# A change to a kernel

A Trainium2 kernel in raw Bass. Each change is traced through the code before it is run; then its result is given, and at the end why.

## The inputs

From the reference program:

~~~python
D_MODEL = 1024
BATCH = 1
SEQ = 256
DEPTH = 2
GRID_W = 64
CTX_LEN = 256
CHUNK = 128
Q_BLOCK = 128
ROPE_THETA = 10000.0
EPS = 1e-6
A_GROUPS = 4
A_GROUP_DIM = 128
A_WIDTH = A_GROUPS * A_GROUP_DIM
B_HEADS = 4
B_KV_HEADS = 2
B_HEAD_DIM = 128
B_Q_WIDTH = B_HEADS * B_HEAD_DIM
B_KV_WIDTH = B_KV_HEADS * B_HEAD_DIM
AB_IN_WIDTH = 2 * A_WIDTH + B_Q_WIDTH + 2 * B_KV_WIDTH
AB_OUT_WIDTH = A_WIDTH + B_Q_WIDTH
C_HEADS = 8
C_Q_RANK = 384
C_KV_RANK = 256
C_NOPE = 128
C_ROPE = 64
C_V = 128
D_FF = 2816
N_EXPERTS = 8
TOP_K = 2
D_FF_EXPERT = 3584
kernel_name = 'hybrid_gmlp_gqa_mla_moe_diffusion_trunk'
_drawn_inputs = setup_inputs
def setup_inputs(seed: int = 0) -> dict:
    key = jax.random.key(seed)
    keys = iter(jax.random.split(key, 40))
    f32 = jnp.float32
    def normal(shape, scale):
        return jax.random.normal(next(keys), shape, f32) * scale
    def gain(shape):
        return 1.0 + normal(shape, 0.02)
    ne = (DEPTH + 1) // 2
    no = DEPTH // 2
    return {
        'x': normal((BATCH, SEQ, D_MODEL), 1.0),
        'c': normal((BATCH, D_MODEL), 1.0),
        'ctx': normal((BATCH, CTX_LEN, D_MODEL), 1.0),
        'c_ctx': normal((D_MODEL,), 1.0),
        'ada_w': normal((DEPTH, D_MODEL, 6 * D_MODEL), 0.5 * D_MODEL ** -0.5),
        'ada_b': normal((DEPTH, 6 * D_MODEL), 0.02),
        'g_pre_mix': gain((DEPTH, D_MODEL)),
        'g_post_mix': gain((DEPTH, D_MODEL)),
        'g_pre_ffn': gain((DEPTH, D_MODEL)),
        'g_post_ffn': gain((DEPTH, D_MODEL)),
        'ab_w_in': normal((ne, D_MODEL, AB_IN_WIDTH), D_MODEL ** -0.5),
        'a_norm_g': gain((ne, A_WIDTH)),
        'a_ws': normal((ne, A_GROUPS, CHUNK, CHUNK), CHUNK ** -0.5),
        'a_bs': normal((ne, A_GROUPS, CHUNK), 0.02),
        'b_qnorm_g': gain((ne, B_HEAD_DIM)),
        'b_knorm_g': gain((ne, B_HEAD_DIM)),
        'ab_w_out': normal((ne, AB_OUT_WIDTH, D_MODEL), AB_OUT_WIDTH ** -0.5),
        'ffn_w_in': normal((ne, D_MODEL, 2 * D_FF), D_MODEL ** -0.5),
        'ffn_w_out': normal((ne, D_FF, D_MODEL), D_FF ** -0.5),
        'mla_w_dq': normal((no, D_MODEL, C_Q_RANK), D_MODEL ** -0.5),
        'mla_qnorm_g': gain((no, C_Q_RANK)),
        'mla_w_uq': normal((no, C_Q_RANK, C_HEADS * (C_NOPE + C_ROPE)), C_Q_RANK ** -0.5),
        'mla_w_dkv': normal((no, D_MODEL, C_KV_RANK + C_ROPE), D_MODEL ** -0.5),
        'mla_kvnorm_g': gain((no, C_KV_RANK)),
        'mla_w_ukv': normal((no, C_KV_RANK, C_HEADS * (C_NOPE + C_V)), C_KV_RANK ** -0.5),
        'mla_w_o': normal((no, C_HEADS * C_V, D_MODEL), (C_HEADS * C_V) ** -0.5),
        'moe_router': normal((no, D_MODEL, N_EXPERTS), D_MODEL ** -0.5),
        'moe_w_in': normal((no, N_EXPERTS, D_MODEL, 2 * D_FF_EXPERT), D_MODEL ** -0.5),
        'moe_w_out': normal((no, N_EXPERTS, D_FF_EXPERT, D_MODEL), D_FF_EXPERT ** -0.5),
    }
def setup_inputs(seed=0):
    import zlib
    import numpy as np
    out = dict(_drawn_inputs(seed))
    spreads = {}
    factors = {'g_pre_mix': 2.855,
     'g_post_mix': 2.866,
     'g_post_ffn': 5.996,
     'a_norm_g': 3.491,
     'a_bs': 3.044,
     'b_qnorm_g': 8.0,
     'b_knorm_g': 7.067,
     'mla_qnorm_g': 6.852,
     'mla_kvnorm_g': 3.679}
    for name, (base, spread) in spreads.items():
        noise = np.random.default_rng([zlib.crc32(name.encode()), seed]).standard_normal(out[name].shape)
        drawn = base * np.exp(spread * noise) if base else spread * noise
        out[name] = jnp.asarray(drawn.astype(out[name].dtype))
    for name, factor in factors.items():
        out[name] = (out[name] * factor).astype(out[name].dtype)
    return out
~~~

## The kernel

This version passes the check below. Parts that the changes do not touch are left out, as marked.

~~~python
from contextlib import ExitStack
import numpy as np
import concourse.bass as bass
from concourse import mybir
ALU = mybir.AluOpType
ACT = mybir.ActivationFunctionType
AXX = mybir.AxisListType.X
F32 = mybir.dt.float32
F32R = mybir.dt.float32r
BF16 = mybir.dt.bfloat16
I32 = mybir.dt.int32
U32 = mybir.dt.uint32
P = 128
# ... lines 14 to 18 left out
NB = NTOK // P
# ... lines 20 to 28 left out
UNIT = 2048
# ... lines 30 to 40 left out
FULLS = [sum(kind in "HX" for kind in KIND[:v]) for v in range(NE + 1)]
LIGHTS = [sum(kind in "XL" for kind in KIND[:v]) for v in range(NE + 1)]
# ... lines 43 to 61 left out
    for c in range(NCH):
        for js in (range(4), range(4, 6)):
            order += [(part, 6 * c + j) for part in range(2) for j in js]
    return order
PLACES = [(2 * p + part, idx) for p in range(PAIRS) for part, idx in pair_order()]
PLACES += [(2 * PAIRS + part, idx) for part, idx in last_order()]
PLACE = {unit: m for m, unit in enumerate(PLACES)}
FCHUNKS = [sum({"H": NW, "X": NCH, "L": 0}[kind] for kind in KIND[:v]) for v in range(NE + 1)]
LCHUNKS = [sum({"H": 0, "X": NCH, "L": NW}[kind] for kind in KIND[:v]) for v in range(NE + 1)]
N_ABIN = [0, 2, 4, 6]
N_ABOUT = 8
N_FIN = 12
N_FOUT = N_FIN + 22
# ... lines 75 to 84 stand in the diff
C_ID, C_TRI, C_IOTA = 0, 128, 256
C_CB, C_SB = 512, 768
C_CC, C_SC = 1024, 1152
C_EPS, C_I8 = 1280, 1281
C_D8 = 1289
C_IOL = 1298
C_N = 1426
def constants():
    k = np.zeros((P, C_N), np.float32)
    k[:, C_ID:C_ID + P] = np.eye(P)
    k[:, C_TRI:C_TRI + P] = np.triu(np.ones((P, P)), 1)
    k[:, C_IOTA:C_IOTA + P] = np.arange(P)
    k[:, C_IOTA + P:C_IOTA + 2 * P] = P + np.arange(P) % GROUP["X"]
# ... lines 98 to 114 left out
def trunk(nc, x, c, ctx, c_ctx, ada_w, ada_b, g_pre_mix, g_post_mix, g_pre_ffn, g_post_ffn,
# ... lines 116 to 119 left out
    with es:
# ... lines 121 to 136 left out
        K = sb("K", [P, C_N])
# ... lines 138 to 147 left out
        PS = es.enter_context(nc.psum_tensor("PS", [P, 8, 512], F32))
        gg_dram = nc.dram_tensor("gg_scratch", [6, D], F32).ap()
        ident = K[:, C_ID:C_ID + P]
# ... lines 151 to 155 left out
        unit_used = sem("unit_used")
# ... lines 157 to 159 left out
        def raw_free(sp, u, it=0):
            if u < RAW:
                return
            if u - RAW < len(ORDER) and ORDER[u - RAW] == "a":
                sp.wait_ge(ada_used, RAW_A.index(u - RAW) + 1)
            else:
                n = RAW_M.index(u - RAW) if u - RAW < len(ORDER) else u - RAW - N_ADA
# ... lines 167 to 212 left out
        def load_ada(sp, a):
            u = RAW_A[a]
            layer, g, k = a // 24, a // 8 % 3, a % 8
            raw_free(sp, u)
            sp.dma_start(raw[u % RAW][:, :], ada_w[layer, k * P:(k + 1) * P, g * UNIT:(g + 1) * UNIT]).then_inc(raw_loaded[u % RAW], 16)
        def split_high(act, n, ih=0, width=UNIT, src=None):
# ... lines 219 to 221 left out
            if n >= SPL:
                act.wait_ge(unit_used, n - SPL + 1 + ih * 6)
            act.activation(high[n % SPL][:, 0:width], buf[:, 0:width], ACT.Copy).then_inc(high_made, 1)
# ... lines 225 to 231 left out
        def vector_low(dve, n, ih=0, width=UNIT, src=None):
            split_low(dve, n, ih, 0 if makers(n) == 1 else width // 2, width, src)
# ... lines 234 to 253 left out
        qT = work[:, 8192:10240].rearrange("p (h t) -> p h t", h=4)
        kT = work[:, 10240:11264].rearrange("p (h t) -> p h t", h=2)
# ... lines 256 to 304 left out
        for name in """consts_loaded pack_loaded x_loaded mixc_loaded gg_loaded gg_stored
                rt_loaded rt_high rt_ready lt_copied logits_turned out_stored
                pack_turned vec_ready act_zeroed act_ready rows_copied cols_turned cols_taken cols_ready
                gate_cols gate_turned gate_rows ws_turned ws_ready dve_step
                gelu_made q_copied kv_copied gn_ms gn_root vn_ready mix_done gated cat_turned
                cat_high cat_low qk_turned qk_ready qn_ready kn_ready
# ... lines 311 to 321 left out
        DIAGS = [sum(p[0] for p in PRE[:i + 1]) for i in range(4)]
# ... lines 323 to 351 left out
        def pre_act_chunks(act, i):
            nb, layer, place = PRE[i]
            m, k0 = pre, KD * i
            def upper(k):
# ... lines 356 to 358 left out
                act.activation(ahk[:, k, 0:nb * P], SCR[k % 4][:, 0:nb * P], ACT.Copy).then_inc(m["high"], 1)
# ... lines 360 to 384 left out
        def pre_dve(dve, link):
# ... lines 386 to 389 left out
            for b in range(NB):
                dve.tensor_scalar(diag[:, b * P:(b + 1) * P], ident, sc[:, RSTD + b:RSTD + b + 1], None,
                                  ALU.mult).then_inc(pre["diag"], 1)
        def pre_dve_chunks(dve, i, between=None):
            nb, layer, place = PRE[i]
            m, k0 = pre, KD * i
            for k in range(KD):
# ... lines 397 to 400 left out
                if between and k == 1:
                    between()
# ... lines 403 to 423 left out
        def norm_act(act, i, y, ready, between=None):
# ... lines 425 to 432 left out
            for b in range(nb + 1):
                if b == nb - 1 and between:
                    between()
# ... lines 436 to 441 left out
        def y_ready(act, i, b, last):
            if b < RES[i][0] - 1:
                act.wait_ge(s["y_done"], YDONE[i] + b + 1)
            else:
                act.wait_ge(unit_used, last)
# ... lines 447 to 451 left out
        def norm_dve(dve, i, y, gate, link, between=None):
# ... lines 453 to 458 left out
            for b in range(nb + 1):
                if b == nb - 1 and between:
                    between()
# ... lines 462 to 472 left out
                        if b == 1 and nb > LB:
                            dve.wait_ge(s["resid_done"], RDONE[i] + 1)
                if b and i < 3:
                    norm(x_norm(i, b - 1), SS + b - 1, MS + b - 1, RSTD + b - 1)
                    dve.tensor_scalar(diag[:, (b - 1) * P:b * P], ident, sc[:, RSTD + b - 1:RSTD + b], None,
                                      ALU.mult).then_inc(pre["diag"], 1)
        def ps_rows(b):
            return PS[:, 2 * b:2 * b + 2, :].rearrange("p a n -> p (a n)")
        PB = [work[:, 4096:5120], XC[:, 0:1024]]
        PT = [[work[:, 6144:7168], work[:, 7168:8192]], [tmp[:, :], mixc[:, 0:1024]]]
        qrT = XC[:, 1024:2048].rearrange("p (h t) -> p h t", h=4)
        ATT = [dict(n=16, scale=HD ** -0.5), dict(n=16, scale=(HD + CROPE) ** -0.5)]
        MX, NBI, SUM, REC = 16, 32, 48, 64
# ... lines 486 to 492 stand in the diff
                k0, nk = att_keys(a, i)
                if i >= 2:
                    pe.wait_ge(m["exp"], i - 1)
                o = PS[:, i % 2, 0:nk]
                if a == 0:
                    h, t0 = (i // 2) % 4, (SEQ if i >= 8 else 0) + (i % 2) * P
                    last = pe.matmul(o, qT[:, h, t0:t0 + P], kT[:, h // 2, k0:k0 + nk], start=True, stop=True)
                else:
                    h, t0, r = i // 2, (i % 2) * P, 64 * ((i // 2) % 2)
                    pe.matmul(o, qnT[:, h, t0:t0 + P], knT[:, h, :], start=True, stop=False)
                    last = pe.matmul(o, qrT[r:r + 64, h // 2, t0:t0 + P], krT[r:r + 64, :], start=False, stop=True)
                last.then_inc(m["scored"], 1)
            def turn(i):
                k0, nk = att_keys(a, i)
                pe.wait_ge(m["p"], i + 1)
                if i >= 2:
                    pe.wait_ge(m["pt"], i - 1)
                for k in range(nk // P):
                    last = pe.transpose(PS[:, 2 + i % 2, k * P:(k + 1) * P],
                                        PB[a][:, (i % 2) * 512 + k * P:(i % 2) * 512 + (k + 1) * P], ident)
                last.then_inc(m["turned"], 1)
            def values(h):
                k0, nk = att_keys(a, 2 * h)
                pe.wait_ge(m["pt"], 2 * h + 2)
                if h >= 2:
                    pe.wait_ge(m["low"], h - 1)
                pt = PT[a][h % 2].rearrange("p (k q) -> p k q", k=4)
                for k in range(nk // P):
                    kb = k0 // P + k
                    v = KV[:, kb, 256 + ((h % 4) // 2) * P:256 + ((h % 4) // 2 + 1) * P] if a == 0 else V1[:, kb, h * P:(h + 1) * P]
                    last = pe.matmul(PS[:, 4 + h % 2, 0:256], v, pt[:, k, :], start=(k == 0), stop=(k == nk // P - 1))
                last.then_inc(m["o"], 1)
# ... lines 525 to 530 stand in the diff
                    values((i - 3) // 2)
        def att_out(a, h, t):
            if a == 0:
                return t[0][:, 4 + h % 4, (h // 4) * SEQ:(h // 4 + 1) * SEQ]
            return t[1][:, h, :]
        def att_act(act, a, between=None):
            m = att[a]
            n = ATT[a]["n"]
            def exp(i):
                nk = att_keys(a, i)[1]
                act.wait_ge(m["bias"], i + 1)
                if i >= 2:
                    act.wait_ge(m["turned"], i - 1)
# ... lines 544 to 546 left out
            def copy(i):
# ... lines 548 to 551 left out
                    act.wait_ge(m["o"], h - 1)
                pt = PT[a][h % 2].rearrange("p (k q) -> p k q", k=4)
                act.activation(pt[:, 0:nk // P, (i % 2) * P:(i % 2 + 1) * P],
                               PS[:, 2 + i % 2, 0:nk].rearrange("p (k q) -> p k q", q=P), ACT.Copy).then_inc(m["pt"], 1)
            def upper(h):
                act.wait_ge(m["o"], h + 1)
                act.activation(att_out(a, h, (ahk, och)), PS[:, 4 + h % 2, 0:256], ACT.Copy).then_inc(m["high"], 1)
            for i in range(n + 3):
                if i < n:
                    exp(i)
                if 2 <= i < n + 2:
                    copy(i - 2)
                if i >= 3 and (i - 3) % 2 == 1:
# ... lines 565 to 571 stand in the diff
                nk = att_keys(a, i)[1]
                dve.wait_ge(m["scored"], i + 1)
                link(dve.tensor_reduce(sc[:, MX + i:MX + i + 1], PS[:, i % 2, 0:nk], AXX, ALU.max))
                dve.tensor_scalar(sc[:, NBI + i:NBI + i + 1], sc[:, MX + i:MX + i + 1], -ATT[a]["scale"], None,
                                  ALU.mult).then_inc(m["bias"], 1)
            def norm(i):
                nk = att_keys(a, i)[1]
                dve.wait_ge(m["exp"], i + 1)
                link(dve.reciprocal(sc[:, REC + i:REC + i + 1], sc[:, SUM + i:SUM + i + 1]))
                p = PB[a][:, (i % 2) * 512:(i % 2) * 512 + nk]
                dve.tensor_scalar(p, p, sc[:, REC + i:REC + i + 1], None, ALU.mult).then_inc(m["p"], 1)
            def lower(h):
                dve.wait_ge(m["high"], h + 1)
                dve.tensor_tensor(att_out(a, h, (alk, ocl)), PS[:, 4 + h % 2, 0:256],
                                  att_out(a, h, (ahk, och)).bitcast(F32), ALU.subtract).then_inc(m["low"], 1)
            for i in range(n + 3):
                if i < n:
                    peak(i)
                if 1 <= i < n + 1:
# ... lines 591 to 596 stand in the diff
            dve.wait_ge(ada_used, 8 * (g + 1))
            if g:
                dve.wait_ge(s["cols_turned"], g)
            dve.tensor_copy(rows[g // 3], PS[:, bank, :]).then_inc(s["rows_copied"], 1)
        def cols_take(dve, g, bank):
            dve.wait_ge(s["cols_turned"], g + 1)
            t = PS[:, bank, :].rearrange("p (k q r) -> p q k r", k=4, q=4)
            dst = modall[:, g * 16:(g + 1) * 16, :].rearrange("p (q k) s -> p q k s", q=4)
            dve.tensor_copy(dst, t[:, :, :, 0:2]).then_inc(s["cols_taken"], 1)
        def rows_of(w):
            return w.rearrange("(k p) n -> p k n", p=P)
        abin, about = rows_of(ab_w_in[0]), rows_of(ab_w_out[0])
        fin, fout = rows_of(ffn_w_in[0]), rows_of(ffn_w_out[0])
# ... lines 610 to 637 left out
        def _(sp):
# ... lines 639 to 650 left out
                load_unit(sp, N_ABIN[ch] + kh, abin[:, 4 * kh:4 * kh + 4, ch * 512:(ch + 1) * 512])
            for a in range(8):
                load_ada(sp, a)
            abin_unit(0, 0)
            for a in range(8, 12):
                load_ada(sp, a)
            abin_unit(0, 1)
            for a in range(12, 16):
                load_ada(sp, a)
            for kh in range(2):
                abin_unit(1, kh)
                for a in range(4):
                    load_ada(sp, 16 + 4 * kh + a)
# ... lines 664 to 672 stand in the diff
                for _ in range(ADA_AFTER[2 * j] + ADA_AFTER[2 * j + 1]):
                    load_ada(sp, a)
                    a += 1
            for j in range(11):
                load_unit(sp, N_FOUT + j, fout[:, 2 * j:2 * j + 2, :])
            for j in range(13):
                load_unit(sp, N_MLA + j, mla_src(j))
            def wide_up(v, e, c):
                wi, rows = rows_of(moe_w_in[0, e]), 8 // WN[c]
                for gu in range(2):
                    for j in range(WN[c]):
                        expert_unit(sp, v, UPS[c] + gu * WN[c] + j,
                                    wi[:, rows * j:rows * j + rows, bass.ds(c * 1024 + gu * D_FFE, WIDTH[c])])
# ... lines 686 to 778 left out
        def _(act):
# ... lines 780 to 791 left out
            for k in range(KD):
                act.wait_ge(pre["turned"], k + 1)
                act.activation(XT[:, k, SEQ:], PS[:, 6 + k % 2, 0:SEQ], ACT.Copy).then_inc(s["xt_act"], 1)
# ... lines 795 to 797 left out
            for ch in range(4):
                end = N_ABIN[ch] + 2
                for n in range(ahead, min(end + 2, N_ABOUT)):
                    split_high(act, n)
                ahead = max(ahead, min(end + 2, N_ABOUT))
                if ch >= 2:
                    act.wait_ge(s["gn_ms"], ch - 1)
                    act.activation(sc[:, 96:112], sc[:, 96:112], ACT.Sqrt).then_inc(s["gn_root"], 1)
                act.wait_ge(unit_used, end)
                for b in range(NB):
                    src = PS[:, (ch % 2) * 4 + b, :]
                    if ch < 2:
                        act.activation((U, V)[ch][:, b, :], src, ACT.Gelu_apprx_tanh).then_inc(s["gelu_made"], 1)
                    else:
                        act.activation((Q, KV)[ch - 2][:, b, :], src, ACT.Copy).then_inc(s[("q_copied", "kv_copied")[ch - 2]], 1)
            def gates_out(i, n, bank):
                act.wait_ge(s["gate_turned"], i + 1)
                act.activation(grow[0:8 * n, :], PS[0:8 * n, bank, 0:P], ACT.Copy).then_inc(s["gate_rows"], 1)
                act.wait_ge(s["gate_rows"], i + 1)
# ... lines 817 to 823 stand in the diff
            act.wait_ge(s["gn_ms"], 3)
            act.activation(sc[:, 96:104], sc[:, 96:104], ACT.Sqrt).then_inc(s["gn_root"], 1)
            for g in range(4):
                act.wait_ge(s["cat_turned"], g + 1)
                act.activation(ahk[:, g, :], PS[:, 2 + g, :], ACT.Copy).then_inc(s["cat_high"], 1)
            for h in range(4, 6):
                qk_move(h)
            att_act(act, 0, lambda j: split_high(act, N_ABOUT + j))
            act.wait_ge(att[0]["o"], 8)
            act.wait_ge(s["gg_stored"], 16)
            act.dma_start(GG, gg_dram[0:2].partition_broadcast(P)).then_inc(s["gg_loaded"], 16)
            split_high(act, N_ABOUT + 3)
            split_high(act, N_FIN)
            norm_act(act, 0, ps_rows, lambda b: y_ready(act, 0, b, N_ABOUT + 4), lambda: split_high(act, N_FIN + 1))
            split_high(act, N_FIN + 2)
            pre_act_chunks(act, 1)
            def ffn_silu(f):
                if f % 2 == 0:
                    act.wait_ge(s["g_done"], f // 2 + 1)
                else:
                    act.wait_ge(unit_used, N_FIN + f)
# ... lines 845 to 851 left out
            act.wait_ge(unit_used, N_FOUT)
            def hidden_high(f):
                act.wait_ge(s["hid_made"], f + 1)
                act.activation(fh[:, f % 4, :], HID[:, f, :], ACT.Copy).then_inc(s["fd_high"], 1)
# ... lines 856 to 858 left out
            for d in range(9):
                act.wait_ge(unit_used, N_FOUT + d + 1)
# ... lines 861 to 871 left out
            act.wait_ge(unit_used, N_MLA + 2)
            for b in range(2):
                act.activation(cqn[:, b, :], PS[:, b, 0:CQ], ACT.Copy).then_inc(s["c_copied"], 1)
            for j in (4, 5):
                split_high(act, N_MLA + j, 0, MLA_W[j])
            act.wait_ge(unit_used, N_MLA + 4)
            for b in range(NB):
                act.activation(ckvn[:, b, :], PS[:, 2 + b, 0:CKV], ACT.Copy).then_inc(s["c_copied"], 1)
                act.activation(kr2[:, b, 0:CROPE], PS[:, 2 + b, CKV:CKV + CROPE], ACT.Copy).then_inc(s["c_copied"], 1)
# ... lines 881 to 883 left out
            for k in range(5):
                act.wait_ge(s["c_scaled"], k + 1)
                dst = cqh[:, k, :] if k < 3 else ckh[:, k - 3, :]
                act.activation(dst, tmp[:, (k % 2) * 512:(k % 2) * 512 + (256 if k < 3 else 512)], ACT.Copy).then_inc(s["c_high"], 1)
            for b in range(2):
                act.wait_ge(s["qr_done"], b + 1)
                act.activation(qrt[:, b, :], PS[:, b, :], ACT.Copy).then_inc(s["qr_copied"], 1)
            for h in range(8):
                act.wait_ge(*((s["qn_done"], h + 1) if h < 7 else (unit_used, N_MLA + 7)))
                act.activation(qnT[:, h, :], PS[:, 2 + h % 4, 0:256], ACT.Copy).then_inc(s["qn_moved"], 1)
            act.wait_ge(s["kr_turned"], 1)
            act.activation(krT, PS[:, 7, :], ACT.Copy).then_inc(s["kr_copied"], 1)
            for n in range(N_MLA + 7, N_MLA + 9):
                split_high(act, n, 0, MLA_W[n - N_MLA])
            for p in range(4):
                act.wait_ge(s["qr_turned"], p + 1)
                act.activation(qrT[:, p, :], PS[:, 6 + p % 2, 0:256], ACT.Copy).then_inc(s["qr_moved"], 1)
            for j in range(16):
                act.wait_ge(*((s["kv_done"], j + 1) if j < 15 else (unit_used, N_MLA + 9)))
                dst = knT[:, j, :] if j < 8 else V1[:, (j - 8) // 2, ((j - 8) % 2) * 512:((j - 8) % 2 + 1) * 512]
                act.activation(dst, PS[:, j % 6, :], ACT.Copy).then_inc(s["kv_moved"], 1)
# ... lines 905 to 911 left out
            act.activation(RTh, RT, ACT.Copy).then_inc(s["rt_high"], 1)
# ... lines 913 to 919 left out
            def tokens(h, hf):
                act.wait_ge(s["xg_scaled"], h * 2 + hf + 1)
                act.activation(xgh[:, 4 * hf:4 * hf + 4, :].rearrange("p k t -> p (k t)"),
                               tmp[:, hf * 512:(hf + 1) * 512], ACT.Copy).then_inc(s["xg_high"], 1)
            def silu(n, ih, par):
                act.wait_ge(unit_used, n + ih * 6)
                act.activation(sg[:, par, :], PS[:, 0, :], ACT.Silu).then_inc(s["esilu_made"], 1)
            def turned(count, par):
                act.wait_ge(s["ht_done"], count)
                act.activation(hth[:, par, :], PS[:, 4, :], ACT.Copy).then_inc(s["ht_high"], 1)
# ... lines 930 to 933 left out
            def light_turned(v, c):
                w = WIDTH[c] // 2
                act.wait_ge(s["lh_turned"], LCHUNKS[v] + c + 1)
                act.activation(lu[:, 0:w], PS[:, 2, 0:w], ACT.Copy).then_inc(s["lh_made"], 1)
            def wide_silu(h, used, w):
                act.wait_ge(unit_used, N_MOE + h * VISIT + used)
                act.activation(sgw[:, 0:w], PS[:, 0:w // 512, :].rearrange("p a n -> p (a n)"), ACT.Silu).then_inc(s["esilu_made"], 1)
            def wide_turned(v, c, w):
                act.wait_ge(s["ht_done"], FCHUNKS[v] + c + 1)
                act.activation(hwh[:, 0:w], PS[:, 0:w // 512, :].rearrange("p a n -> p (a n)"), ACT.Copy).then_inc(s["ht_high"], 1)
# ... lines 944 to 967 left out
            def joint_visit(v, h):
                used, light, turns = VISIT * PAIRS, 12, LCHUNKS[v]
                for c in range(NCH):
# ... lines 971 to 980 left out
                    act.activation(eh, PS[:, 2, 0:P], ACT.Copy).then_inc(s["lh_made"], 1)
# ... lines 982 to 984 left out
                    act.activation(ju, PS[:, 4, 0:256], ACT.Copy).then_inc(s["lh_made"], 1)
# ... lines 986 to 1025 left out
        def _(dve):
# ... lines 1027 to 1056 left out
            rows_copy(dve, 0, 0)
            cols_take(dve, 0, 1)
            dve.wait_ge(s["cols_taken"], 1)
# ... lines 1060 to 1062 left out
            pre_dve_chunks(dve, 0, lambda: vector_low(dve, 0))
            dve.wait_ge(s["ws_turned"], 1)
            dve.tensor_copy(wsT, PS[:, 3, :].rearrange("p (g i) -> p g i", g=4)).then_inc(s["ws_ready"], 1)
            for n in (1, 2):
                vector_low(dve, n)
# ... lines 1068 to 1086 left out
            rows_copy(dve, 1, 7)
            cols_take(dve, 1, 6)
            for n in range(3, 6):
                vector_low(dve, n)
            rows_copy(dve, 2, 3)
            cols_take(dve, 2, 2)
            vector_low(dve, 6)
            dve.wait_ge(s["cols_taken"], 3)
# ... lines 1095 to 1101 left out
            vector_low(dve, 7)
# ... lines 1103 to 1136 left out
            link(dve.tensor_reduce(kss, sq, AXX, ALU.add))
            dve.tensor_scalar(sc[:, 96:104], sc[:, 96:104], 1.0 / P, EPS, ALU.mult, ALU.add).then_inc(s["gn_ms"], 1)
            dve.wait_ge(s["gn_root"], 3)
            link(dve.reciprocal(sc[:, 112:120], sc[:, 96:104]))
            for b in range(NB):
                kb = kv4[:, b, :, :]
                link(dve.tensor_tensor(kb, kb, sc[:, 112 + 2 * b:114 + 2 * b].unsqueeze(2).broadcast_to([P, 2, P]), ALU.mult))
                last = dve.tensor_tensor(kb, kb, kgb.unsqueeze(1).broadcast_to([P, 2, P]), ALU.mult)
                if b < LB:
                    link(last)
                    last = rope(KV[:, b, 0:256], 2, HD, K[:, C_CB + b * HD:C_CB + (b + 1) * HD],
                                K[:, C_SB + b * HD:C_SB + (b + 1) * HD], tmp[:, 0:256])
                if b < NB - 1:
# ... lines 1150 to 1156 stand in the diff
            pre_dve_chunks(dve, 1)
            vector_low(dve, N_FIN + 2)
            def ffn_hidden(f):
                dve.wait_ge(s["silu_made"], f + 1)
                if f % 2 == 0:
                    dve.wait_ge(s["u_done"], f // 2 + 1)
                else:
                    dve.wait_ge(unit_used, N_FIN + f + 1)
                dve.tensor_tensor(HID[:, f, :], sgf[:, f % 2, :], PS[:, 2 * (f % 2) + 1, :], ALU.mult).then_inc(s["hid_made"], 1)
            for f in range(22):
                ffn_hidden(f)
# ... lines 1168 to 1176 stand in the diff
            for f in range(4):
                hidden_low(f)
            vector_low(dve, N_FOUT + 2)
            dve.wait_ge(s["cols_taken"], 6)
            mod_ready(1, 0, 6)
            dve.wait_ge(s["gate_rows"], 1)
            gates(1, 1)
            link(gain_scale(1, 0))
            gain_scale(1, 1).then_inc(s["cols_ready"], 1)
            for d in range(9):
                for f in range(2 * d + 4, min(2 * d + 6, 22)):
                    hidden_low(f)
                n = N_FOUT + d + 3
                vector_low(dve, n, 0, UNIT if n < N_MLA else MLA_W[n - N_MLA])
            norm_dve(dve, 1, ps_rows, lambda b: GG[:, b // LB, :], link, lambda: vector_low(dve, N_MLA + 1, 0, MLA_W[1]))
            pre_dve_chunks(dve, 2)
            for j in (2, 3):
                vector_low(dve, N_MLA + j, 0, MLA_W[j])
# ... lines 1195 to 1198 left out
            for j in (4, 5):
                vector_low(dve, N_MLA + j, 0, MLA_W[j])
# ... lines 1201 to 1211 left out
            vector_low(dve, N_MLA + 6, 0, MLA_W[6])
# ... lines 1213 to 1236 left out
            for n in range(N_MLA + 7, N_MLA + 9):
                vector_low(dve, n)
            att_dve(dve, 1, link, lambda j: vector_low(dve, N_MLA + 9 + j))
            vector_low(dve, N_MLA + 12)
# ... lines 1241 to 1301 left out
            def low_units(v, h, n, js, i=0):
                for j in js:
                    vector_low(dve, N_MOE + n + j, h * NCH + i * 2, src=expert_raw(v, n + j, i))
            def hidden(count, n, ih, par):
                dve.wait_ge(s["esilu_made"], count)
                dve.wait_ge(unit_used, n + ih * 6)
# ... lines 1308 to 1355 left out
            def wide_hidden(v, c, h, used, bank, w):
                dve.wait_ge(s["esilu_made"], FCHUNKS[v] + c + 1)
                dve.wait_ge(unit_used, N_MOE + h * VISIT + used)
# ... lines 1359 to 1387 left out
            def gated(kind, t, h):
                dve.wait_ge(unit_used, N_MOE + VISIT + h * VISIT)
# ... lines 1390 to 1394 left out
                    last = dve.tensor_scalar(lyg, PS[:, 5 if kind == "P" else 3, :], lgslot, None, ALU.mult)
# ... lines 1396 to 1475 left out
            def gather_first(v, h, e, pos, between=None):
                select(e, pos).then_inc(s["sel_made"], 1)
                if between:
                    between()
# ... lines 1480 to 1503 left out
        def _(pe):
# ... lines 1505 to 1509 left out
            def ada(a, bank):
                g, k, u = a // 8, a % 8, RAW_A[a]
                if k == 0 and g:
                    pe.wait_ge(s["rows_copied"], g)
                pe.wait_ge(raw_loaded[u % RAW], 16 * (u // RAW + 1))
                for q in range(4):
                    last = pe.matmul(PS[32 * q:32 * q + 32, bank, :], act2[:, k, :], raw[u % RAW][:, q * 512:(q + 1) * 512],
                                     start=(k == 0), stop=(k == 7))
                last.then_inc(ada_used, 1)
            def ada_turn(g, bank):
                pe.wait_ge(s["rows_copied"], g + 1)
                for k in range(4):
                    last = pe.transpose(PS[:, bank, k * P:(k + 1) * P], rows[g // 3][:, k * P:(k + 1) * P], ident)
                last.then_inc(s["cols_turned"], 1)
            pe.wait_ge(s["vec_ready"], 1)
            for a in range(2):
                ada(a, 0)
            pre_pe(pe, 0)
            for a in range(2, 8):
                ada(a, 0)
            ada_turn(0, 1)
            pe.wait_ge(s["cols_taken"], 1)
            for ch in range(4):
                for kh in range(2):
# ... lines 1534 to 1536 left out
                    for b in range(NB):
                        if kh == 0 and ch == 0 and b == NB - 2:
                            pe.wait_ge(s["mixc_loaded"], 64)
                            for g in range(4):
                                last = pe.transpose(PS[:, 3, g * P:(g + 1) * P], work[:, 10240 + g * P:10240 + (g + 1) * P], ident)
# ... lines 1542 to 1546 left out
                        if kh == 0 and ch in (1, 2) and b == 2:
                            pe.wait_ge(s["cols_taken"], ch + 1)
# ... lines 1549 to 1555 left out
                        if b == NB - 1:
                            last.then_inc(unit_used, 1)
                        if ch == 0:
                            if (kh, b) == (0, 0):
                                pe.wait_ge(s["xt_act"], KD)
                            ada(8 + 4 * kh + b, 7)
                        if ch == 1 and (kh, b) == (0, 2):
                            pe.wait_ge(s["gelu_made"], NB)
                        if ch == 1 and 4 * kh + b >= 2:
                            for a in ((16,), (17,), (18,), (19,), (20, 21), (22, 23))[4 * kh + b - 2]:
                                ada(a, 3)
                        if ch in (1, 2) and (kh, b) == (0, 0):
                            ada_turn(ch, 6 if ch == 1 else 2)
            pe.wait_ge(s["vn_ready"], 1)
            pe.wait_ge(s["q_copied"], NB)
            for b in range(NB):
                if b >= 2:
                    pe.wait_ge(s["gated"], b - 1)
                for g in range(4):
                    last = pe.matmul(PS[:, b % 2, g * P:(g + 1) * P], wsT[:, g, :], V[:, b, g * P:(g + 1) * P],
                                     start=True, stop=True)
                last.then_inc(s["mix_done"], 1)
            def qk_turn(h):
                if h >= 2:
# ... lines 1580 to 1586 stand in the diff
            for h in range(4):
                qk_turn(h)
            pe.wait_ge(s["gated"], NB)
            pe.wait_ge(s["gate_cols"], 1)
            pe.transpose(PS[0:32, 0, 0:P], gcol[:, 0:32], ident).then_inc(s["gate_turned"], 1)
            for g in range(4):
# ... lines 1593 to 1603 stand in the diff
                for hf in range(2):
                    last = product(pe, PS[:, o + hf, :], a_h, a_l, wh[:, hf * 512:(hf + 1) * 512], wl[:, hf * 512:(hf + 1) * 512],
                                   first, final)
                return last
            def about_block(j, b):
                wh, wl = halves(N_ABOUT + j, 2)
                for k in range(2):
                    kk = 2 * j + k
                    last = row_products(2 * b, wh[:, k, :], wl[:, k, :], ahk[:, kk, b * P:(b + 1) * P], alk[:, kk, b * P:(b + 1) * P],
                                        kk == 0, kk == KD - 1)
# ... lines 1614 to 1622 stand in the diff
                        unit_ready(pe, N_ABOUT + j)
                    last = about_block(j, b)
                    if b == NB - 1:
                        last.then_inc(unit_used, 1)
                if b < NB - 1:
                    last.then_inc(s["y_done"], 1)
            pre_pe(pe, 1)
            a = 24
            for f in range(22):
                j = f % 2
                for gu in range(2):
                    n = N_FIN + f - j + gu
                    if j == 0:
                        unit_ready(pe, n)
                    if gu == 0 and f >= 2:
                        pe.wait_ge(s["hid_made"], f - 1)
                    wh, wl = (t[:, :, j * P:(j + 1) * P] for t in halves(n, KD))
                    for k in range(KD):
                        if f == gu == 0:
                            low_ready(pe, 1, k)
                        last = product(pe, PS[:, 2 * (f % 2) + gu, :], wh[:, k, :], wl[:, k, :], ahk[:, k, :], alk[:, k, :],
                                       k == 0, k == KD - 1)
                    last.then_inc(s[("g_done", "u_done")[gu]] if j == 0 else unit_used, 1)
                for _ in range(ADA_AFTER[f]):
# ... lines 1647 to 1653 stand in the diff
                wh, wl = halves(N_FOUT + d, 2)
                for k in range(2):
                    f = 2 * d + k
                    if b == 0:
                        pe.wait_ge(s["fd_ready"], f + 1)
                    last = row_products(2 * b, wh[:, k, :], wl[:, k, :], fh[:, f % 4, b * P:(b + 1) * P], fl[:, f % 4, b * P:(b + 1) * P],
                                        f == 0, f == 21)
                return last
            for d in range(9):
                unit_ready(pe, N_FOUT + d)
                for b in range(NB):
                    last = fout_block(d, b)
                last.then_inc(unit_used, 1)
            for b in range(NB):
                for d in (9, 10):
# ... lines 1669 to 1671 left out
                    if b == NB - 1:
                        last.then_inc(unit_used, 1)
# ... lines 1674 to 1677 left out
            pe.transpose(PS[0:16, 3, 0:P], gcol[:, 0:16], ident).then_inc(s["gate_turned"], 1)
            for j in range(4):
                if j == 2:
                    pe.wait_ge(s["gate_rows"], 2)
# ... lines 1682 to 1692 left out
                last.then_inc(unit_used, 1)
            pe.wait_ge(s["c_copied"], 11)
            for k in range(5):
                if k >= 2:
                    pe.wait_ge(s["c_scaled"], k - 1)
                for b in range(LB if k < 3 else NB):
                    t = cqn[:, b, k * P:(k + 1) * P] if k < 3 else ckvn[:, b, (k - 3) * P:(k - 2) * P]
                    last = pe.transpose(PS[:, 6 + k % 2, b * P:(b + 1) * P], t, ident)
# ... lines 1701 to 1718 left out
            last.then_inc(unit_used, 3)
            pe.wait_ge(s["c_scaled"], 5)
            pe.wait_ge(s["kr_ready"], 1)
            for b in range(NB):
                last = pe.transpose(PS[:, 7, b * P:(b + 1) * P], kr2[:, b, :], ident)
# ... lines 1724 to 1726 left out
            for p in range(4):
                if p >= 2:
                    pe.wait_ge(s["qr_moved"], p - 1)
                for b in range(LB):
                    last = pe.transpose(PS[:, 6 + p % 2, b * P:(b + 1) * P], qrt[:, b, p * P:(p + 1) * P], ident)
# ... lines 1732 to 1750 left out
            last.then_inc(unit_used, 2)
            pe.wait_ge(s["kv_moved"], 16)
            pe.wait_ge(s["qr_moved"], 4)
            att_pe(pe, 1)
# ... lines 1755 to 1762 left out
            for j in range(2):
# ... lines 1764 to 1766 left out
                last.then_inc(unit_used, 1)
            for b in range(LB):
                for j in (2, 3):
# ... lines 1770 to 1772 left out
                    if b == LB - 1:
                        last.then_inc(unit_used, 1)
# ... lines 1775 to 1796 left out
            def turn(count, par):
                pe.wait_ge(s["h_made"], count)
                for j in range(4):
                    last = pe.transpose(PS[:, 4, j * P:(j + 1) * P], hh[:, par, j * P:(j + 1) * P], ident)
                last.then_inc(s["ht_done"], 1)
            def up(n, ih):
                for gu in range(2):
                    for kh in range(2):
# ... lines 1805 to 1811 left out
                        last.then_inc(unit_used, 1)
# ... lines 1813 to 1816 left out
            def down(n, ih, count, par):
                pe.wait_ge(s["ht_ready"], count)
                for j in range(2):
# ... lines 1820 to 1828 left out
                    last.then_inc(unit_used, 1)
            def wide_up(h, c, parts=(0, 1)):
                for gu in parts:
                    for j in range(WN[c]):
# ... lines 1833 to 1841 left out
                        last.then_inc(unit_used, 1)
            def wide_turn(v, c, w):
                pe.wait_ge(s["h_made"], FCHUNKS[v] + c + 1)
                for j in range(w // P):
                    last = pe.transpose(PS[:, j // 4, (j % 4) * P:(j % 4 + 1) * P], hhw[:, j * P:(j + 1) * P], ident)
                last.then_inc(s["ht_done"], 1)
            def wide_down_unit(h, idx, j):
# ... lines 1849 to 1856 left out
                last.then_inc(unit_used, 1)
# ... lines 1858 to 1872 left out
            def light_turn(v, c):
                pe.wait_ge(s["lu_ready"], LCHUNKS[v] + c + 1)
                for f in range(WIDTH[c] // 256):
                    last = pe.transpose(PS[:, 2, f * P:(f + 1) * P], lu[:, f * P:(f + 1) * P], ident)
# ... lines 1877 to 1927 left out
            def turn_select(bank):
                for b in range(LB):
                    pe.transpose(PS[:, bank, b * P:(b + 1) * P], SEL[:, b, :], ident)
# ... lines 1931 to 1933 left out
            def joint_selects():
                sels = [(SEL, 0, gsel), (jsel, 0, gsel), (jsel, P, lgsel)]
                for i, (sel, o, _) in enumerate(sels):
                    for b in range(LB):
                        pe.transpose(PS[:, 2 * (i // 2), (2 * (i % 2) + b) * P:(2 * (i % 2) + b + 1) * P], sel[:, b, o:o + P], ident)
# ... lines 1939 to 1942 left out
            def turn_selects():
                for i, sel in enumerate((SEL, LSEL)):
                    for b in range(LB):
                        pe.transpose(PS[:, 4, (2 * i + b) * P:(2 * i + b + 1) * P], sel[:, b, :], ident)
# ... lines 1947 to 1986 left out
            def joint_visit(v, h, t):
# ... lines 1988 to 1990 left out
                def full_up(c, gu):
                    for kh in range(2):
# ... lines 1993 to 1999 left out
                        last.then_inc(unit_used, 1)
# ... lines 2001 to 2030 left out
                for c in range(NCH):
# ... lines 2032 to 2042 left out
                    pe.transpose(PS[:, 2, 0:P], eu, ident).then_inc(s["lh_turned"], 1)
# ... lines 2044 to 2050 left out
                    for f in range(2):
                        last = pe.transpose(PS[:, 4, f * P:(f + 1) * P], ju[:, f * P:(f + 1) * P], ident)
# ... lines 2053 to 2107 left out
~~~

## The check

Each version is built for the chip and then run in the instruction-level simulator with its race detector on. The run must end, and the outputs must be finite and agree with the reference within bounds. A version can fail by a data race, a semaphore race, a deadlock, NaN or inf, wrong values, a read of memory that it has not written, or a refusal by the build. The simulator fills memory that was never written with NaN and refuses most reads of bytes that still belong to an earlier tile.

## Change 1, to the kernel above

~~~diff
--- before.py
+++ after.py
@@ -75,10 +75,10 @@
 N_MLA = N_FOUT + 11
 N_MOE = N_MLA + 13
 N_ADA = 48
-ADA_AFTER = [2, 2, 2, 2] + [1] * 16 + [0, 0]
-ORDER = "a" * 8 + "m" + "a" * 4 + "m" + "aaaam" * 2 + "aaaa" + "m" * 8
+ADA_AFTER = [1] * 8 + [0] * 14
+ORDER = "a" * 8 + "m" + "a" * 4 + "m" + "aaaam" * 2 + "aaaa" + "m" * 4 + "a" * 8 + "aam" * 4
 ORDER += "".join("mm" + "a" * (ADA_AFTER[2 * j] + ADA_AFTER[2 * j + 1]) for j in range(11)) + "m" * 24
-ADA_DONE = [f for f in range(20) if sum(ADA_AFTER[:f + 1]) % 8 == 0]
+ADA_DONE = [7]
 RAW_M = [u for u, kind in enumerate(ORDER) if kind == "m"]
 RAW_A = [u for u, kind in enumerate(ORDER) if kind == "a"]
 assert len(RAW_M) == N_MOE and len(RAW_A) == N_ADA
@@ -486,7 +486,7 @@
         BETWEEN = [9, 11, 13]
         def att_keys(a, i):
             return (0, NTOK) if a == 1 or i < 8 else (SEQ, CTX)
-        def att_pe(pe, a):
+        def att_pe(pe, a, step=None):
             m = att[a]
             n = ATT[a]["n"]
             def scores(i):
@@ -525,6 +525,8 @@
             for i in range(n + 3):
                 if i < n:
                     scores(i)
+                if step:
+                    step(i)
                 if 2 <= i < n + 2:
                     turn(i - 2)
                 if i >= 3 and (i - 3) % 2 == 1:
@@ -565,7 +567,7 @@
                     upper((i - 3) // 2)
                 if between and i in BETWEEN:
                     between(BETWEEN.index(i))
-        def att_dve(dve, a, link, between=None):
+        def att_dve(dve, a, link, between=None, step=None):
             m = att[a]
             n = ATT[a]["n"]
             def peak(i):
@@ -591,6 +593,8 @@
                     norm(i - 1)
                 if i >= 3 and (i - 3) % 2 == 1:
                     lower((i - 3) // 2)
+                if step:
+                    step(i)
                 if between and i in BETWEEN:
                     between(BETWEEN.index(i))
         def rows_copy(dve, g, bank):
@@ -664,9 +668,13 @@
             for ch in (2, 3):
                 for kh in range(2):
                     abin_unit(ch, kh)
+            for a in range(24, 32):
+                load_ada(sp, a)
             for j in range(4):
+                load_ada(sp, 32 + 2 * j)
+                load_ada(sp, 33 + 2 * j)
                 load_unit(sp, N_ABOUT + j, about[:, 2 * j:2 * j + 2, :])
-            a = 24
+            a = 40
             for j in range(11):
                 for gu in range(2):
                     load_unit(sp, N_FIN + 2 * j + gu, fin[:, :, gu * D_FF + j * 256:gu * D_FF + (j + 1) * 256])
@@ -817,7 +825,7 @@
                 act.dma_start(gg_dram[4 * i:4 * i + n].rearrange("g (k p) -> (g k) p", p=P), grow[0:8 * n, :]).then_inc(s["gg_stored"], 16)
             def qk_move(h):
                 act.wait_ge(s["qk_turned"], h + 1)
-                act.activation(qT[:, h, :] if h < 4 else kT[:, h - 4, :], PS[:, 6 + h % 2, :], ACT.Copy).then_inc(s["qk_ready"], 1)
+                act.activation(qT[:, h, :] if h < 4 else kT[:, h - 4, :], PS[:, 6 + h % 2 if h < 4 else h - 4, :], ACT.Copy).then_inc(s["qk_ready"], 1)
             for h in range(4):
                 qk_move(h)
             gates_out(0, 4, 0)
@@ -1150,7 +1158,14 @@
                     link(last)
             last.then_inc(s["kn_ready"], 1)
             cat_lower()
-            att_dve(dve, 0, link, lambda j: vector_low(dve, N_ABOUT + j))
+            def conditioning(i):
+                if i == 4:
+                    rows_copy(dve, 3, 6)
+                if i == 10:
+                    cols_take(dve, 3, 6)
+            att_dve(dve, 0, link, lambda j: vector_low(dve, N_ABOUT + j), conditioning)
+            rows_copy(dve, 4, 7)
+            cols_take(dve, 4, 6)
             vector_low(dve, N_ABOUT + 3)
             vector_low(dve, N_FIN)
             norm_dve(dve, 0, ps_rows, lambda b: GG[:, b // LB, :], link, lambda: vector_low(dve, N_FIN + 1))
@@ -1168,9 +1183,9 @@
                 if f < 21:
                     vector_low(dve, N_FIN + f + 3)
                 if f in ADA_DONE:
-                    rows_copy(dve, 3 + ADA_DONE.index(f), 4)
+                    rows_copy(dve, 5 + ADA_DONE.index(f), 4)
                 if f - 1 in ADA_DONE:
-                    cols_take(dve, 3 + ADA_DONE.index(f - 1), 7)
+                    cols_take(dve, 5 + ADA_DONE.index(f - 1), 7)
             def hidden_low(f):
                 dve.wait_ge(s["fd_high"], f + 1)
                 dve.tensor_tensor(fl[:, f % 4, :], HID[:, f, :], fh[:, f % 4, :].bitcast(F32), ALU.subtract).then_inc(s["fd_ready"], 1)
@@ -1580,7 +1595,7 @@
                     pe.wait_ge(s["qk_ready"], h - 1)
                 for b in range(NB):
                     t = Q[:, b, h * P:(h + 1) * P] if h < 4 else KV[:, b, (h - 4) * P:(h - 3) * P]
-                    last = pe.transpose(PS[:, 6 + h % 2, b * P:(b + 1) * P], t, ident)
+                    last = pe.transpose(PS[:, 6 + h % 2 if h < 4 else h - 4, b * P:(b + 1) * P], t, ident)
                 last.then_inc(s["qk_turned"], 1)
             pe.wait_ge(s["qn_ready"], 1)
             pe.wait_ge(s["kv_copied"], NB)
@@ -1593,11 +1608,20 @@
                 for b in range(NB):
                     last = pe.transpose(PS[:, 2 + g, b * P:(b + 1) * P], U[:, b, g * P:(g + 1) * P], ident)
                 last.then_inc(s["cat_turned"], 1)
+            pe.wait_ge(s["qk_ready"], 4)
+            for a in range(24, 32):
+                ada(a, 6)
             pe.wait_ge(s["kn_ready"], 1)
+            pe.wait_ge(s["gate_rows"], 1)
             for h in range(4, 6):
                 qk_turn(h)
             pe.wait_ge(s["qk_ready"], 6)
-            att_pe(pe, 0)
+            def conditioning(i):
+                if i == 8:
+                    ada_turn(3, 6)
+                if 8 <= i < 16:
+                    ada(24 + i, 7)
+            att_pe(pe, 0, conditioning)
             pe.wait_ge(att[0]["low"], 8)
             pe.wait_ge(s["cat_low"], 4)
             def row_products(o, wh, wl, a_h, a_l, first, final):
@@ -1614,9 +1638,14 @@
                 return last
             for j in range(2):
                 unit_ready(pe, N_ABOUT + j)
-                for b in range(NB):
-                    last = about_block(j, b)
-                last.then_inc(unit_used, 1)
+                for b in range(NB - 1):
+                    about_block(j, b)
+                if j == 0:
+                    pe.wait_ge(s["cols_taken"], 4)
+                    ada_turn(4, 6)
+            pe.wait_ge(s["cols_taken"], 5)
+            for j in range(2):
+                about_block(j, NB - 1).then_inc(unit_used, 1)
             for b in range(NB):
                 for j in (2, 3):
                     if b == 0:
@@ -1647,7 +1676,7 @@
                     ada(a, 4)
                     a += 1
                 if f - 1 in ADA_DONE:
-                    ada_turn(3 + ADA_DONE.index(f - 1), 7)
+                    ada_turn(5 + ADA_DONE.index(f - 1), 7)
             pe.wait_ge(s["cols_taken"], 6)
             pe.wait_ge(s["hid_made"], 22)
             def fout_block(d, b):
~~~

### Trace

1. The diff, hunk by hunk.
 - Constants: `ADA_AFTER = [1] * 8 + [0] * 14`; `ORDER` gains 8 "a" plus "aam" * 4 for the first four late units; `ADA_DONE = [7]`.
 - `att_pe` and `att_dve` gain `step`, called after `scores(i)` on TensorE and after `lower` on VectorE.
 - SP loads ada 24..31, then pairs 32..39 with the about units, then starts at `a = 40`.
 - `qk_move` and `qk_turn` use bank `h - 4` (0, 1) for h = 4, 5.
 - VectorE: rows_copy 3 from bank 6 at i == 4, cols_take 3 from bank 6 at i == 10; after attention rows_copy 4 from bank 7, cols_take 4 from bank 6. The FFN loop handles group 5.
 - TensorE: ada 24..31 into bank 6 before `kn_ready`; new waits `qk_ready` 4 and `gate_rows` 1; ada 32..39 into bank 7 in attention; ada_turn(3, 6), ada_turn(4, 6); the about blocks for b = 3 are postponed.

2. Counts in ORDER. Ada: 8+4+8+4 = 24, then 8+8 = 16, then sum(ADA_AFTER) = 8, in all 48 = N_ADA. Units "m": 1+1+2+4 = 8, then 4 gives 12 = N_FIN, then 22, then 24: 58. N_MOE = 12+22+11+13 = 58. Both asserts hold.
 SP order: the old `"m" * 8` covered abin chunks 2, 3 (4 units) and about (4 units). The new string gives 4 m, 8 a, then a a m four times; SP issues abin 4 units, ada 24..31, then (32,33), unit 8, and so on. It matches. In the FFN, for j the string gives mm then two ada for j = 0..3; SP loads 40..47. This matches.

3. Does the raw ring deadlock? SP fills slots in ORDER, and `raw_free` waits for the unit RAW earlier. RAW's value is left out. Consumption order must not need a later load before an earlier slot is released.
 TensorE consumes ada 24..31 before attention and 32..39 at steps 8..15. Units "m" are released by the splits. `split_high(act, N_ABOUT + j)` runs in attention at i = 9, 11, 13, with `vector_low` at the same steps.
 Unit 8 (first late) stands after ada 32, 33; unit 9 after 34, 35; unit 10 after 36, 37; unit 11 after 38, 39. At PE step 8 ada 32 is used, step 9 ada 33, step 10 ada 34, step 11 ada 35, step 12 ada 36, step 13 ada 37, step 14 ada 38, step 15 ada 39.
 ScalarE at i = 9 (after exp(9), copy(7), upper(3)) waits for unit 8. To be loaded, its slot needs the occupant RAW places earlier to be used. With any RAW ≥ 1 this is an earlier unit in ORDER. If RAW = 4, unit 8's occupant is ada 31 - one or two places before 32: already used before attention. If RAW were 2, the occupant would be ada 32, used at PE step 8.
 
4. Follow the cross-waits in step order. PE step 8: scores(8) waits exp 7; ada_turn(3,6); ada(32, 7); turn(6); PE step 9: scores(9), ada(33), turn(7), values(3). ScalarE step 9: exp(9) needs bias(9), copy(7) needs turned(7) i.e. PE step 9, upper(3) is for i = 9: (9-3)//2 = 3 needs o 4 = PE step 9. Then split_high(8). At that moment ada 32, 33 are issued, so unit 8 loads for RAW ≥ 1. Step 11: ada 34, 35 issued by PE step 11, upper(4) needs PE step 11; unit 9 likewise. Step 13: unit 10 likewise. PE step 10 needs ada 34, whose slot's occupant is RAW before. With RAW = 2 the occupant is ada 33 (the unit 8 stands between), already used; with RAW = 1 it is unit 8, released by its splits at step 9, which depend on PE step 9 only. VectorE step 9 `lower(3)` needs high 4. So no cycle through the ring in these steps at any RAW.
 `split_high` also waits `unit_used >= n - SPL + 1`. Units 8..10 were split at these steps before, and abin units are all used by then. For n = N_ABOUT + 3 = 11 and N_FIN = 12 the wait is examined at step 10.

5. Bank 6 for ada 24..31: who holds it before? qk_turn uses 6 + h % 2 for h = 0..3; bank 6 is read by qk_move(2) and bank 7 by qk_move(3). `pe.wait_ge(s["qk_ready"], 4)` closes both. The group begins with k == 0, g = 3: `pe.wait_ge(s["rows_copied"], 3)`; rows 0, 1, 2 were copied earlier. Four column tiles write partitions 32q..32q+31 of one bank, each its own quadrant, so `start` per quadrant is its own zero region.
 Cat turns use banks 2..5, not 6.

6. Banks 0, 1 for qk h = 4, 5. Bank 0's previous uses: mix_done products (b % 2) read by VectorE under `gated` NB, waited; the gate transpose into bank 0, read by `gates_out` on ScalarE with `gate_rows` increment. `pe.wait_ge(s["gate_rows"], 1)` closes it. Bank 1: gated. `qk_turn(h)` also waits `qk_ready` h - 1 (3, 4). Then att scores(0) writes bank 0 after `qk_ready` 6. Closed.
 Is `gate_rows` 1 reached without PE? ScalarE: qk_move 0..3, gates_out, needs gate_turned 1, issued before the cat turns. The gg_stored dma is on ScalarE after waiting gate_rows. Good. The 4 cat turns are followed by ScalarE copies from banks 2..5, with no PE wait on them here; cat_high is on ScalarE ahead of qk_move(4).
 Attention's first turn writes bank 2 at step 2; the cat banks 2..5 must be drained by `cat_high` and `cat_low`. TensorE's turn(0) waits m["p"] 1, from VectorE after `cat_lower()` (before att_dve), so the cat reads precede it; ScalarE's cat reads precede qk_move(4) and qk_move(5), and qk_ready 6 is awaited.

7. rows_copy(3, 6) at VectorE i == 4: waits ada_used 32 and cols_turned 3; all issued before attention. It writes `rows[1]` (3 // 3); rows[0] was groups 0..2. Where rows[1] lies is left out. Formerly it was first written during the FFN; now it is written at attention step 4. Does it alias an attention buffer? The deciding line is among the lines left out. It cannot be seen. The old use was at f in ADA_DONE, during the FFN: the attention buffers could have shared with it.
 What are the known attention buffers? work 4096..8192 (PB, PT), tmp, mixc, XC, qT 8192..10240, kT 10240..11264, Q, KV, U, V, ahk/alk. rows are [P, 512] tiles. A two-element `rows` list, indexed g // 3 by layer, suggests one tile for layer 0 and another for layer 1 chosen for lifetime. Whether the second lies on free bytes stays open; the verdict cannot rest on it alone.

8. TensorE's ada_turn(3, 6) at i == 8 waits `rows_copied` 4 (VectorE step 4), then overwrites bank 6 that rows_copy read: ordered. VectorE step 4 needs PE step 4 only. cols_take(3, 6) at VectorE step 10 waits cols_turned 4; PE step 8. Fine. ada(32, 7) has k == 0, g = 4: waits rows_copied 4. Bank 7 was last read by qk_move(3), covered by qk_ready 4. Banks 6, 7 are not touched by attention: scores 0, 1, turns 2, 3, values 4, 5.
 Does act2 survive? `ada` reads `act2[:, k, :]` formerly through the FFN, so it lives. `i` runs 8..15 giving a = 32..39, u by RAW_A, semaphore value 16 * (u // RAW + 1). Correct.
 modall group 3 is written at columns 48..63; cols_take previously ran in the FFN; modall is its own array of groups, and `mod_ready` for layer 0 reads earlier groups.

9. After attention VectorE: rows_copy(4, 7) waits ada_used 40 and cols_turned 4, writes rows[1]. The transposes of group 3 read rows[1]; cols_turned 4 orders that. Bank 7 read by VectorE. cols_take(4, 6) waits cols_turned 5, which is TensorE's ada_turn(4, 6), placed after the j == 0 about blocks for b = 0, 1, 2. It waits cols_taken 4 (bank 6 drained) and rows_copied 5.
 TensorE before it: att low 8 and cat_low 4 (VectorE done in attention), unit_ready(8) needs the high and low of unit 8: ScalarE's high and VectorE's half of the low at step 9, the other half by GpSimd's `pool_low`, which waits only for `high_made`. So it is reached. VectorE's cols_take(4) then blocks until then; vector_low(11) and N_FIN follow. No PE wait on those comes before. No cycle.
 Bank use: about_block(j, b) writes 2b, 2b+1: b = 0..2 use 0..5. b = 3 uses 6, 7, held back. `pe.wait_ge(s["cols_taken"], 5)` follows the j == 1 loop: bank 6 read by cols_take(4), bank 7 by rows_copy(4) earlier on VectorE. rows_copied 5 was awaited in ada_turn, so bank 7 is closed also.

10. unit_used order: formerly incremented after unit 8's b = 3, then unit 9's. Now both come at the end of j = 1: about_block(0, 3) → +1, about_block(1, 3) → +1. Values are the same; they arrive later. Who waits? ScalarE `split_high(N_ABOUT + 3)` (n = 11) waits unit_used ≥ 12 - SPL; N_FIN: 13 - SPL; the splits for unit 9 and 10 as well. With SPL small this matters: TensorE at j = 1 does unit_ready(9), before any release of unit 8. Unit 9's split waits 10 - SPL, made at step 11 of attention with unit_used 8, so SPL ≥ 2; unit 10 at step 13 waits 11 - SPL ≤ 8 since PE could not have passed attention: `att_pe` precedes about, and values(7) needs ScalarE's later copies. So SPL ≥ 3. Then unit 11 waits unit_used ≥ 12 - 3 = 9 at worst, after both j blocks; unit 9 is split already. No cycle.
 VectorE's `vector_low(11)` after cols_take(4) needs the same release, and TensorE's cols_taken 5 wait needs only cols_take(4) before it in VectorE order. Good.
 Does the tail of the about loop (j = 2, 3 with b) depend on something else? unit_ready(10), (11) at b == 0; unit 11 needs unit_used 9, available.
 The accumulate order per bank stays kk = 0..3 for b = 3: about_block(0, 3) start, then (1, 3). `halves(N_ABOUT)` slots remain since unit_used was not incremented. Correct.

11. FFN with ADA_DONE = [7]: ada 40..47 after f = 0..7 into bank 4, rows_copy(5, 4) at f == 7, ada_turn(5, 7) at f - 1 == 7, cols_take(5, 7) at f == 8. FFN products use banks 0..3, as 2 * (f % 2) + gu. ada(40), k == 0, waits rows_copied 5. Bank 4 was y for b = 2, read by norm before; pre_pe(1) banks are left out, as in the old code where ada(24, 4) began at the same f = 0. Unchanged place.
 Bank 7's earlier tenant is y b = 3 and pre_pe, formerly first turned into at f ≈ 4; now at f = 8, later.
 cols_taken 6 and rows_copied 6 both end alike. The `ada` ring: m pairs at j = 0..3 with two ada each; TensorE uses one per f, so two per j. Matches.

12. SP ordering in the ring with the b = 3 delay: load of N_FIN units waits for raw slots released by splits, not by unit_used of TensorE, unless unit_ready reads raw. No further effect shown.
 Race detector view of PSUM: VectorE reading bank 6 while ScalarE or TensorE works elsewhere; every crossing has a semaphore. rows_copied's waits: one incrementer, VectorE, in order. cols_turned and ada_used likewise, from TensorE.
 `rows_copy` for g = 3 waits only ada_used 32 for bank 6, the increment on matmul completion; Matmuls complete in program order by the Trainium skill's tensor-engine page, so all 4 quadrants are done.

13. ScalarE `norm_act` and the GG path: unaffected, gate_rows 1 still precedes. The gates for layer 1 read modall group 5 after cols_taken 6.
 A same-engine overwrite: cols_take(3) sits between lower and vector_low; neither touches its bytes.

14. Weighing. Every printed crossing closes. The riskiest new access is TensorE's about_block(0, 3) into banks 6 and 7, closed by `pe.wait_ge(s["cols_taken"], 5)`. What stays open is where rows[1] lies, since its first write moves from the FFN into attention; a data race or wrong values would come from that alone. The forecast is a pass, with that reservation.

Verdict before the run: it passes the check (chance of passing: 66 in 100).

### Result

The version failed with a data race.

~~~text
RaceCondition: Single-core race (core 0)
READ(raw3) without proper synchronization with prior op WRITE(raw3) that updates raw_loaded3 to 160, but this READ only waited on raw_loaded3 >= 144. The prior op is SDMA packets on HWDGE queue of SP (qSPDynamicHW) engines 0,1,2,3,4,5,6,7,8,9,10,11,12,13,14,15 (#68 on engine 0).
Prior Instruction I-174 :  SP DMACopy wait:S[low_made2]>=8 out=[dt.float32@raw3_set:[[2048, 128], [256, 8], [1, 256]]] in=[dt.float32@in_ffn_w_in_dram_set+3072:[[5632, 128], [720896, 8], [1, 256]]] queue=qSPDynamicHW mode=Copy oob_is_err=True cce_op=AluOpType.bypass single_packet=False ant_dge_precooked=True  update:S[raw_loaded3]+=16
Current Instruction I-8250 :  PE Matmult wait:S[raw_loaded3]>=96 out=[dt.float32@PS_set+2048:[[4096, 32], [1, 512]]] in=[dt.float32@raw3_set:[[2048, 128], [1, 512]], dt.float32@act2_set+32:[[256, 128], [1, 32]]] start_tensor_calc=False stop_tensor_calc=False tile_size=(128, 32) tile_position=(0, 0) 
~~~

## Trying a fix

TensorE reads raw3 after waiting only for 96, knows of at least 144, and races the DMA that reaches 160. Address offset 2048 at 512 per bank is bank 4; act2 offset 32 is k = 1. So this is `ada(a, 4)` at f = 1. The DMA's offset 3072 is D_FF + 256: unit N_FIN + 3, ORDER position 57. Slot 3 and value 160 give RAW = 6. A wait for 96 on slot 3 means position 33, which is ada 25. The change moved SP to `a = 40` and ada 24..39 earlier, but TensorE's FFN still starts at `a = 24`, so it rereads replaced slots. The repair must make it consume ada 40..47, as SP loads them; VectorE already uses group 5. No other printed counter keeps the old start.

~~~diff
--- before.py
+++ after.py
@@ -1657,5 +1657,5 @@
                     last.then_inc(s["y_done"], 1)
             pre_pe(pe, 1)
-            a = 24
+            a = 40
             for f in range(22):
                 j = f % 2
~~~

With `a = 40`, f = 0..7 uses ada 40..47 from positions 54, 55, 58, 59, 62, 63, 66 and 67, each with its own load wait, and unit loads six positions later wait for the matching `ada_used`. The ring traces without a cycle. `ada(40, 4)` starts group 5 after `rows_copied` 5. The FFN work after f = 1 is still unproven, and a left-out alias or a fault behind this one remains possible, but the mismatch itself is cured. Chance of passing: 88 in 100.

The patched version passed the check.

The run confirms the cause and the patch on the simulator; it was not run on a chip. The fault is cured: TensorE waits for and reads the tiles that SP loads for group 5. No order is added and nothing of the change is given up. The other place, SP's own `a = 40`, could go back to 24 only by undoing the early loads. The remaining doubt about left-out aliases raised no message.

## Why change 1 failed

A read of a ring slot must wait for the load that fills it with the tile meant, and the slot may be refilled only after that use. The rule comes from the code's `raw_free` and `16 * (u // RAW + 1)`. Before the change SP and TensorE both began the FFN at tile 24, so the waits matched. A chip would be harmed (not run): group 5 would be computed from foreign bytes.

The trace in hindsight. Step 11 went wrong: "ada 40..47 after f = 0..7 into bank 4" and "ada(40), k == 0, waits rows_copied 5". It took SP's `a = 40` for TensorE's counter as well. For the counter that stood there, with k = 0, the wait is `rows_copied` 3, long met. Step 11's last check, "Matches", compared counts per f and never the tile numbers.

Step 3 has a slip: with RAW = 4 the occupant before unit 8 (index 42) is index 38, tile 30, not tile 31. RAW is in fact 6, so the occupant is index 36, tile 28; the step's conclusion does not depend on it.

Steps 3 and 4 also misplace `values`, `upper` and `lower`. The condition `(i - 3) % 2 == 1` holds at even i, so `values(3)`, `upper(3)` and `lower(3)` run at step 10, not 9, and `upper(4)` at step 12, not 11. None of them runs at steps 9, 11 and 13, where the splits stand, so the finding of no cycle is not harmed.

Step 12 says that the loads of N_FIN units wait for slots released by splits. With RAW = 6 the loads at indices 52, 53 and 56 follow tiles 36, 37 and 39, whose slots `ada_used` releases; this did not cause the fault either.

Step 14 is false where it says "Every printed crossing closes" and that a data race "would come from that alone": the crossing from SP's loads to TensorE's reads in the FFN was open, in printed lines. The reservation of step 7 about `rows[1]` was not the fault. The patched version writes `rows[1]` at the same places and passes.

To carry over. When loads are moved between phases on the queue that issues them, check the starting index of every engine's own counter over those tiles, also in lines that no hunk touches, and compare tile numbers rather than counts.
